# A change to a kernel

A Trainium2 kernel in Tile. Each change is traced through the code before it is run; then its result is given, and at the end why.

## The inputs

From the reference program:

~~~python
D_MODEL = 1024
BATCH = 1
SEQ = 512
DEPTH = 1
DEC_BATCH = 8
DEC_SEQ = 16
PAST_LEN = 1024
CHUNK = 64
N_MEM = 256
EPS = 1e-6
A_HEADS = 8
A_HEAD_DIM = 64
A_WIDTH = A_HEADS * A_HEAD_DIM
A_PAST_CHUNKS = 8
A_WINDOW = A_PAST_CHUNKS * CHUNK
A_BAND = A_WINDOW + CHUNK
A_MAX_REL = 128
A_N_REL = 2 * A_MAX_REL + 1
B_HEADS = 4
B_HEAD_DIM = 128
B_WIDTH = B_HEADS * B_HEAD_DIM
B_CONV = 4
C_HEADS = 16
C_HEAD_DIM = 64
C_INNER = C_HEADS * C_HEAD_DIM
C_GROUPS = 2
C_STATE = 128
C_XBC = C_INNER + 2 * C_GROUPS * C_STATE
C_CONV = 4
X_HEADS = 4
X_HEAD_DIM = D_MODEL // X_HEADS
D_FF = 2816
F_CONV = 3
IN_SPLITS = (3 * A_WIDTH, 3 * B_WIDTH, B_HEADS, B_HEADS, B_WIDTH, C_INNER, C_XBC, C_HEADS, 3 * D_MODEL)
N_IN = 3 * A_WIDTH + 3 * B_WIDTH + 2 * B_HEADS + B_WIDTH + C_INNER + C_XBC + C_HEADS + 3 * D_MODEL
kernel_name = 'hybrid_chunk_stream_encoder_step'
~~~

The reference program's inputs, by name, type and shape:

~~~text
x_prompt: float32 [1, 512, 1024]
x_sample: float32 [8, 16, 1024]
cache_attn_k: float32 [1, 8, 512, 8, 64]
cache_attn_v: float32 [1, 8, 512, 8, 64]
state_b_conv: float32 [1, 8, 3, 1536]
state_b_rec: float32 [1, 8, 4, 128, 128]
state_c_conv: float32 [1, 8, 3, 1536]
state_c_ssm: float32 [1, 8, 16, 64, 128]
state_ffn_conv: float32 [1, 8, 2, 2816]
cache_mem_k: float32 [1, 8, 256, 4, 256]
cache_mem_v: float32 [1, 8, 256, 4, 256]
mem_prompt: float32 [1, 256, 1024]
norm_mix: float32 [1, 1024]
w_in: float32 [1, 1024, 9240]
a_rel_bias: float32 [1, 257, 8]
b_conv_w: float32 [1, 4, 1536]
b_a_log: float32 [1, 4]
b_dt_bias: float32 [1, 4]
b_norm: float32 [1, 128]
c_conv_w: float32 [1, 4, 1536]
c_conv_b: float32 [1, 1536]
c_dt_bias: float32 [1, 16]
c_a_log: float32 [1, 16]
c_d: float32 [1, 16]
c_norm: float32 [1, 1024]
w_br_a: float32 [1, 512, 1024]
w_br_b: float32 [1, 512, 1024]
w_br_c: float32 [1, 1024, 1024]
w_out: float32 [1, 1024, 1024]
norm_x: float32 [1, 1024]
norm_mem: float32 [1, 1024]
wx_q: float32 [1, 1024, 1024]
wx_k: float32 [1, 1024, 1024]
wx_v: float32 [1, 1024, 1024]
wx_o: float32 [1, 1024, 1024]
norm_ffn: float32 [1, 1024]
w_up: float32 [1, 1024, 5632]
f_conv_w: float32 [1, 3, 2816]
f_conv_b: float32 [1, 2816]
w_down: float32 [1, 2816, 1024]
norm_final: float32 [1024]
~~~

## The kernel

This version passes the check below. Parts that the changes do not touch are left out, as marked.

~~~python
from contextlib import ExitStack
import concourse.bass as bass
import concourse.tile as tile
from concourse import mybir
from concourse.masks import make_identity
F32 = mybir.dt.float32
F32R = mybir.dt.float32r
I32 = mybir.dt.int32
AF = mybir.ActivationFunctionType
ALU = mybir.AluOpType
AX = mybir.AxisListType
PSUM = bass.MemoryType.PSUM
DRAM = bass.MemoryType.DRAM
P = 128
D = 1024
NK = 8
NT = 5
TOK = 640
HALF = 320
FF = 2816
NFF = 22
EPS = 1e-6
NEG = -3.0e38
FA, FS, FB, FC, FP, FX = 0.3, 0.85, 1.0, 1.8, 1.2, 0.5
NGA, NGB, NGC = 5, 2, 5
FN, FR = 2.5, 1.8
FBS, FCP, FCS = 1.2, 1.5, 1.5
NWS = 1
LS, LC, LX = 3, 3, 3
SEQ = (0, 1, 2, 4, 3)
LQ = 1
SKA = 3
MAGIC = float(0x5F3759DF)
NU = 41
NQ = 16
NW = 6
NS = 18
class Enc:
    def __init__(self, ctx, tc, I, O):
        self.tc, self.nc, self.I, self.O = tc, tc.nc, I, O
        e = ctx.enter_context
        self.cst = e(tc.tile_pool(name="cst", bufs=1))
        self.xp4 = e(tc.tile_pool(name="xp4", bufs=4))
        self.up = e(tc.tile_pool(name="up", bufs=NU))
        self.wp = e(tc.tile_pool(name="wp", bufs=NW))
        self.qp = e(tc.tile_pool(name="qp", bufs=NQ))
        self.xpp = e(tc.tile_pool(name="xpp", bufs=2))
        self.sm = e(tc.tile_pool(name="sm", bufs=NS))
        self.ps = e(tc.tile_pool(name="ps", bufs=2, space=PSUM))
        self.dr = e(tc.tile_pool(name="dr", bufs=1, space=DRAM))
        self.n = 0
        self.units, self.posts, self.ended, self.done, self.credit = [], [], [], set(), 0.0
    def nm(self, s):
        self.n += 1
        return f"{s}{self.n}"
    def U(self, s, dt=F32, shape=(P, TOK)):
        return self.up.tile(list(shape), dt, name=self.nm(s), tag="U")
    def Q(self, s):
        return self.qp.tile([P, P], F32, name=self.nm(s), tag="Q")
    def SM(self, s, shape, dt=F32):
        return self.sm.tile(list(shape), dt, name=self.nm(s), tag="sm")
    def C(self, s, shape, dt=F32):
        return self.cst.tile(list(shape), dt, name=s, tag=s)
    def PD(self, s):
        return self.ps.tile([P, 2, 512], F32, name=self.nm(s), tag="D", bufs=2)
    def PP(self, s):
        return self.ps.tile([P, 512], F32, name=self.nm(s), tag="P", bufs=4)
    def add(self, name, gen, after=()):
        self.units.append((name, gen, set(after)))
    def tick(self):
        self.posts = [p for p in self.posts if next(p[1], self) is not self]
        for name in [n for n in self.ended if all(p[0] != n for p in self.posts)]:
            self.ended.remove(name)
            self.done.add(name)
    def post(self, gen):
        if gen is not None and next(gen, self) is not self:
            self.posts.append((self.units[0][0] if self.units else None, gen))
    def step(self):
        if not self.units or not self.units[0][2] <= self.done:
            return None
        name, gen, _ = self.units[0]
        for us in gen:
            return us
        self.units.pop(0)
        if any(p[0] == name for p in self.posts):
            self.ended.append(name)
        else:
            self.done.add(name)
        return 0.0
    def pump(self, us):
        self.credit += us
        while self.credit > 0:
            c = self.step()
            if c is None:
                self.credit = 0.0
                break
            self.credit -= c
    def need(self, *names):
        for name in names:
            while name not in self.done:
                if self.step() is None:
                    assert name in self.ended, name
                    self.tick()
    def drive(self, gen, k=1.0):
        for us in gen:
            self.pump(us * k)
# ... lines 107 to 120 left out
    def fmj(self, wk, X, post, m=P, c=0, nm="fm", split=False):
# ... lines 122 to 124 left out
        X = X() if callable(X) else X
# ... lines 126 to 141 left out
        def part(pair, ps, ks):
            for j, t in enumerate(pair):
                for k in ks:
                    wh, wl = wk[k]
                    xh, xl = X[k]
                    s = slice((t - t0) * P, (t - t0 + 1) * P)
                    for p, (a, b) in enumerate(((xh, wh), (xl, wh), (xh, wl))):
                        self.mm(ps[:, j, :256], a[:, s], b,
                                start=(k == 0 and p == 0), stop=(k == n - 1 and p == 2))
                    if k % 2:
                        yield 0.64
# ... lines 153 to 167 left out
    def load2(self, out, in_):
        self.nc.sync.dma_start(out, in_)
    def mm(self, out, lhsT, rhs, start=True, stop=True):
        self.nc.tensor.matmul(out, lhsT=lhsT, rhs=rhs, start=start, stop=stop)
    def tr(self, out, in_):
        b = in_.base_partition() if callable(in_.base_partition) else in_.base_partition
        k = in_.shape[0]
        self.nc.tensor.transpose(out, in_, self.ident[b:b + k, b:b + k])
    def tt(self, out, a, b, op, eng=None):
        return (eng or self.nc.vector).tensor_tensor(out, a, b, op=op)
    def stt(self, out, a, s, b, op0, op1):
        self.nc.vector.scalar_tensor_tensor(out, a, s, b, op0=op0, op1=op1)
    def act(self, out, in_, f=AF.Copy, **kw):
        self.nc.scalar.activation(out, in_, f, **kw)
    def load(self, out, in_):
        return self.nc.sync.dma_start(out, in_)
    def store(self, out, in_):
        self.nc.scalar.dma_start(out, in_)
    def split(self, h, l, x, eng=None):
        self.act(h, x)
        self.tt(l, x, h.bitcast(F32), ALU.subtract, eng)
    def rsqrt(self, v_in, scale, eps, post=1.0):
        nc, n = self.nc, v_in.shape[1]
        v = self.SM("v", [P, n])
        yi = self.SM("yi", [P, n], I32)
        t = self.SM("t", [P, n])
        nc.vector.tensor_scalar(v, v_in, scale, eps, op0=ALU.mult, op1=ALU.add)
# ... lines 195 to 205 left out
        return y
    def sumsq(self, x, acc):
        n = x.shape[1]
        junk = self.Q("junk") if n <= P else self.U("junk", shape=(P, n))
        self.act(junk[:, :n], x, AF.Square, accum_out=acc)
    def weights(self, w, c0, width, k0, nk, engs=None, loose=False):
        per = 8 * P // width
        out = []
        for a in range(0, nk, per):
            n = min(per, nk - a)
            out += self.split_w(self.raw(w, c0, width, k0 + a, n), n, width, engs, loose)
        return out
    def raw(self, w, c0, width, k0, n):
        raw = self.wp.tile([P, 8 * P // width, width], F32, name=self.nm("raw"), tag="raw", bufs=2)
        src = w[k0 * P:(k0 + n) * P, c0:c0 + width]
        self.last_raw = self.load(raw[:, :n, :], src.rearrange("(k p) c -> p k c", p=P))
        return raw
    def split_w(self, raw, n, width, engs=None, loose=False):
        out = []
        half = raw.shape[1] // 2
        for b in range(0, n, half):
            m = min(half, n - b)
            h, l = ((self.U("w" + a, F32R, (P, half, width)) if loose else
                     self.wp.tile([P, half, width], F32R, name=self.nm("w" + a), tag="w" + a)) for a in "hl")
# ... lines 230 to 237 left out
    def ones(self, name):
        t = self.C(name, [P, P])
        self.nc.gpsimd.memset(t, 1.0)
        return t
    def keep(self, t, pattern, base, cm):
        v = t
        if len(pattern) == 2:
            v = t.rearrange("p (a b) -> p a b", b=pattern[1][1])
        self.nc.gpsimd.affine_select(out=v, in_=v, pattern=pattern, compare_op=ALU.is_ge, fill=0.0,
                                     base=base, channel_multiplier=cm)
    def block(self, t, b):
        self.keep(t, [[-b, P // b], [0, b]], 0, 1)
        self.keep(t, [[b, P // b], [0, b]], b - 1, -1)
# ... lines 251 to 292 left out
    def loads(self):
        I = self.I
# ... lines 295 to 323 left out
    def params(self):
        nc = self.nc
        self.vec = []
        for j, n in enumerate(self.nrows):
            ps = self.PP("vps")
            self.tr(ps[:, :n], self.rows.pop(0)[:n, :])
            o = self.C(f"vec{j}", [P, n])
            self.act(o, ps[:, :n], scale=0.5)
            self.vec.append(o)
        self.nega = self.C("nega", [P, 20])
        self.act(self.nega, self.hp[:, 20:40], AF.Exp)
        nc.vector.tensor_single_scalar(self.nega, self.nega, -1.0, op=ALU.mult)
    def vc(self, name, i):
        j, r = self.vcol[name]
        return self.vec[j][:, r + i:r + i + 1]
    def conv_states(self):
        self.cstate = {}
        while self.cs:
            key, nf, rows, f0, n, t = self.cs.pop(0)
            if f0 == 0:
                self.cstate[key] = self.C(f"st_{key}", [P, nf, rows])
            ps = self.PP("csp")
            for j in range(n):
                self.tr(ps[:, j * rows:(j + 1) * rows], t[:rows, j * P:(j + 1) * P])
            self.act(self.cstate[key][:, f0:f0 + n, :], ps[:, :n * rows].rearrange("p (a b) -> p a b", b=rows))
    def rel_table(self):
        self.relt = self.dr.tile([P, 8, 384], F32, name="relt")
        t = self.U("rel", shape=(8, 384))
        self.load(t[:, 127:384], self.I["a_rel_rev"])
        self.nc.vector.tensor_copy(t[:, 0:127], t[:, 127:128].broadcast_to([8, 127]))
        self.store(self.relt.rearrange("q h c -> h q c"), t.unsqueeze(1).broadcast_to([8, P, 384]))
    def rel_ap(self, h, nq, c0, n):
        return bass.AP(tensor=self.relt.tensor, offset=self.relt.offset + h * 384 + 127 + c0,
                       ap=[[8 * 384 - 1, nq], [1, n]])
    def grow(self, g):
        out = []
        for j in range(2):
            t = self.U("grow", shape=(P, 512))
            self.load(t, g[j * 512:(j + 1) * 512].partition_broadcast(P))
            out.append(t)
        return out
    def XT(self, nm):
        t = [[self.xp4.tile([P, 4, TOK], F32R, name=self.nm(nm + a), tag="X", bufs=4) for _ in range(2)] for a in "hl"]
        return t, [(t[0][k // 4][:, k % 4, :], t[1][k // 4][:, k % 4, :]) for k in range(NK)]
    def token_norm(self, xs):
        nc, n = self.nc, len(xs)
        ss = self.SM("ss", [P, 2, n])
        for i, x in enumerate(xs):
            for j in range(2):
                self.sumsq(x[j][:, :512], ss[:, j, i:i + 1])
        return self.inv_rms(ss)
    def inv_rms(self, ss):
# ... lines 376 to 389 left out
        for _ in range(3):
            self.tt(t, y, w, ALU.mult)
            self.tt(t, t, y, ALU.mult)
            self.stt(y, t, 1.5, y, ALU.add, ALU.mult)
        return y
    def norm_tile(self, x, r, g):
        for j in range(2):
            xn = self.U("xn", shape=(P, 512))
            self.stt(xn, x[j][:, :512], r, g[j], ALU.mult, ALU.mult)
            ps = self.PP("nps")
            for i in range(4):
                self.tr(ps[:, i * P:(i + 1) * P], xn[:, i * P:(i + 1) * P])
            yield j, ps.rearrange("p (a b) -> p a b", b=P)
    def norm_T(self, x, gain, to, groups=((0, 1), (2, 3), (4,))):
        (H, L), _ = to
        r = None
        for tiles, nxt in zip(groups, groups[1:] + (None,)):
            r = r or self.token_norm([x[t] for t in tiles])
            yield FR
            rn = self.token_norm([x[t] for t in nxt]) if nxt else None
            for i, t in enumerate(tiles):
                s = slice(t * P, (t + 1) * P)
                for j, ps in self.norm_tile(x[t], r[:, i:i + 1], gain):
                    self.act(H[j][:, :, s], ps)
                    self.tt(L[j][:, :, s], ps, H[j][:, :, s].bitcast(F32), ALU.subtract)
                    yield FR
            r = rn
    def load_x(self, t):
        src = self.I["x_prompt"][0, t * P:(t + 1) * P] if t < 4 else \
            self.I["x_sample"].rearrange("b s d -> (b s) d")
        out = []
        for j in range(2):
            x = self.U("x", shape=(P, 512))
            self.load(x, src[:, j * 512:(j + 1) * 512])
            out.append(x)
        return out
    def conv(self, ps, key, f, hist, taps, bias, lt):
        nc = self.nc
        step = hist + 16
        base = hist + 512
        xp = self.xpp.tile([P, 688], F32, name=self.nm("xp"), tag="xp")
        nc.gpsimd.memset(xp[:, :hist], 0.0)
        smp = xp[:, base:base + 8 * step].rearrange("p (b c) -> p b c", c=step)
        nc.vector.tensor_copy(smp[:, :, :hist], self.cstate[key][:, f, :].rearrange("p (b c) -> p b c", c=hist))
        self.act(xp[:, hist:hist + HALF], ps[:, 0, :HALF])
        self.act(xp[:, hist + HALF:base], ps[:, 1, :192])
        self.act(smp[:, :, hist:], ps[:, 1, 192:HALF].rearrange("p (b c) -> p b c", c=16))
        t, i, nb = lt
        nc.gpsimd.tensor_copy(t[:, i * hist:(i + 1) * hist], xp[:, 512:512 + hist])
        nc.gpsimd.tensor_copy(
            t[:, (nb + 8 * i) * hist:(nb + 8 * i + 8) * hist].rearrange("p (b c) -> p b c", c=hist),
            xp[:, 512 + step:512 + 9 * step].rearrange("p (b c) -> p b c", c=step)[:, :, :hist])
        n = base + 8 * step - hist
        acc = self.xpp.tile([P, 688], F32, name=self.nm("xc"), tag="xc")
        if bias is None:
            nc.vector.tensor_scalar(acc[:, :n], xp[:, :n], taps[0], None, op0=ALU.mult)
        else:
            nc.vector.tensor_scalar(acc[:, :n], xp[:, :n], taps[0], bias, op0=ALU.mult, op1=ALU.add)
        for i in range(1, hist + 1):
            self.stt(acc[:, :n], xp[:, i:i + n], taps[i], acc[:, :n], ALU.mult, ALU.add)
        return acc[:, :512], acc[:, base:base + 8 * step].rearrange("p (b c) -> p b c", c=step)[:, :, :16]
    def silu_conv(self, ps, key, f, hist, taps, bias, lt, nm):
        ap, as_ = self.conv(ps, key, f, hist, taps, bias, lt)
        o = self.U(nm)
        os = o[:, 512:].rearrange("p (b c) -> p b c", c=16)
        self.act(o[:, :512], ap, AF.Tanh)
        self.act(os, as_, AF.Tanh)
        self.stt(o[:, :512], o[:, :512], 1.0, ap, ALU.add, ALU.mult)
        self.stt(os, os, 1.0, as_, ALU.add, ALU.mult)
        return o
    def store_conv(self, lt, cols, hist, op, os):
        t, _, nb = lt
        pt = self.PP("cst")
        n = 9 * hist * nb
        (self.tr if n > 64 else lambda o, x: self.mm(o, x, self.ident))(pt[:n, :P], t[:, :n])
        o = self.Q("cso")
        self.act(o[:n, :], pt[:n, :P])
        s = os[0].rearrange("b i c -> (b i) c")
        for i, c in enumerate(cols):
            self.store(op[0, 0, :, c:c + P], o[i * hist:(i + 1) * hist, :])
            self.store(s[:, c:c + P], o[(nb + 8 * i) * hist:(nb + 8 * i + 8) * hist, :])
    def decays(self, X):
        nc = self.nc
        w = self.I["w_in"][0]
        raw = self.wp.tile([P, 8, 32], F32, name="rawd", tag="raw", bufs=2)
# ... lines 475 to 487 left out
        self.tick()
        sb = self.U("dsb")
        self.act(sb.rearrange("p (a b) -> p a b", a=2), ps[:, :, :HALF])
        self.post(self.decays_post(sb))
    def decays_post(self, sb):
        nc = self.nc
        yield
        raw_ = self.Q("draw")[:, :5 * 24].rearrange("p (a b) -> p a b", b=24)
        p1, p2 = self.tr5(lambda t: sb[:, t * P:(t + 1) * P])
        for o, p in ((raw_[:, 0:4, :], p1), (raw_[:, 4:5, :], p2[:, :P])):
            nc.vector.tensor_reduce(o, p.rearrange("p (t j c) -> p t c j", j=4, c=32)[:, :, 0:24, :], axis=AX.X, op=ALU.add)
        self.beta = self.C("beta", [P, NT, 4])
        self.act(self.beta, raw_[:, :, 0:4], AF.Tanh, scale=0.5)
        nc.vector.tensor_scalar(self.beta, self.beta, 0.5, 0.5, op0=ALU.mult, op1=ALU.add)
        x = self.Q("spx")[:, :5 * 20].rearrange("p (a b) -> p a b", b=20)
        bc = self.hp[:, 0:20].unsqueeze(1).broadcast_to([P, NT, 20])
        self.tt(x, raw_[:, :, 4:24], bc, ALU.add)
        e = self.Q("spe")[:, :5 * 20].rearrange("p (a b) -> p a b", b=20)
        self.stt(e, x, -1.0, x, ALU.mult, ALU.max)
        self.act(e, e, AF.Exp, scale=-1.0)
        s = self.Q("sps")[:, :5 * 20].rearrange("p (a b) -> p a b", b=20)
        nc.vector.tensor_single_scalar(s, e, 2.0, op=ALU.add)
# ... lines 510 to 515 left out
        for k in range(7, 0, -1):
            self.stt(p, p, 1.0 / (2 * k + 1), s2, ALU.add, ALU.mult)
        self.stt(p, p, 1.0, s, ALU.add, ALU.mult)
        nc.vector.tensor_single_scalar(x, x, 0.0, op=ALU.max)
        self.sp = self.C("sp", [P, NT, 20])
        self.stt(self.sp, p, 2.0, x, ALU.mult, ALU.add)
        self.g = self.C("g", [P, NT, 20])
        self.tt(self.g, self.sp, self.nega.unsqueeze(1).broadcast_to([P, NT, 20]), ALU.mult)
        yield
        yield
        pc = self.PP("pcum")
        gp = self.g[:, 0:4, :].rearrange("p a b -> p (a b)")
        gs = self.g[:, 4, :]
        self.mm(pc[:, 0:80], self.mi, gp)
        self.mm(pc[:, 80:100], self.mi_s, gs)
        self.mm(pc[:, 100:180], self.ms, gp)
        self.mm(pc[:, 180:200], self.ms_s, gs)
        self.mm(pc[:, 200:280], self.one, gp)
        gb = self.C("gb", [P, 8, 4])
        self.tt(gb, self.blkc.unsqueeze(2).broadcast_to([P, 8, 4]),
                gs[:, 0:4].unsqueeze(1).broadcast_to([P, 8, 4]), ALU.mult)
        self.mm(pc[:, 280:312], self.one, gb.rearrange("p a b -> p (a b)"))
        ex = self.C("dex", [P, 312])
        self.act(ex, pc[:, :312], AF.Exp)
        self.gc = self.C("gc", [P, NT, 20])
        nc.vector.tensor_copy(self.gc, pc[:, 0:100].rearrange("p (a b) -> p a b", b=20))
        self.egc = ex[:, 0:100].rearrange("p (a b) -> p a b", b=20)
        self.erem = ex[:, 100:200].rearrange("p (a b) -> p a b", b=20)
        self.etot = ex[:, 200:280].rearrange("p (a b) -> p a b", b=20)
        self.etot_s = ex[:, 280:312].rearrange("p (a b) -> p a b", b=4)
        self.negc = self.C("negc", [P, NT, 4])
        nc.vector.tensor_single_scalar(self.negc, self.egc[:, :, 0:4], -1.0, op=ALU.mult)
        self.kdsc = self.C("kdsc", [P, NT, 4])
        self.tt(self.kdsc, self.erem[:, :, 0:4], self.beta, ALU.mult)
        self.dt = self.sp[:, :, 4:20]
        yield
        p1 = self.PP("gct")
        self.tr(p1[:20 * NT, :P], self.gc.rearrange("p a b -> p (a b)"))
        self.act(sb[:20 * NT, :P], p1[:20 * NT, :P])
        self.gcd = self.dr.tile([NT, 20, P], F32, name="gcd")
        self.store(self.gcd.rearrange("t h c -> (t h) c"), sb[:20 * NT, :P])
    def decay(self, out, t, h, eng=None):
        c = self.gc[:, t, h:h + 1]
        (eng or self.nc.vector).tensor_scalar(out, out, c, c, op0=ALU.min, op1=ALU.subtract)
    def tr5(self, src, cols=None):
        p1, p2 = self.PP("t5a"), self.PP("t5b")
        for t in range(4):
            self.tr(p1[:, t * P:(t + 1) * P], src(t))
        self.tr(p2[:, :P], src(4))
        return p1, p2
    def gdn_dense(self, h, X):
        nc = self.nc
        w = self.I["w_in"][0]
        bc3 = lambda ap, n: ap.unsqueeze(2).broadcast_to([P, n, P])
        r5 = lambda t: t.rearrange("p (a b) -> p a b", b=P)
        res = self.RB[h] = {}
        lt = self.Q("lt")
        def post(kind):
            f = kind * 4 + h
            def run(ps):
                c = self.silu_conv(ps, "b", f, 3, [self.vc("bcw", i * 12 + f) for i in range(4)], None,
                                   (lt, kind, 3), "bc")
# ... lines 578 to 595 left out
                if kind == 0:
                    r = self.rsqrt(ss, 1.0, EPS)
                    sc = res["sc"] = self.SM("bsc", [P, 5, NT])
                    rq, rk = r[:, :NT], r[:, NT:]
                    self.stt(sc[:, 0, :], ss[:, NT:], EPS, rk, ALU.add, ALU.mult)
                    self.tt(sc[:, 1, :], rk, rk, ALU.mult)
                    self.tt(sc[:, 2, :], sc[:, 1, :], self.kdsc[:, :, h], ALU.mult)
                    self.tt(sc[:, 1, :], sc[:, 1, :], self.beta[:, :, h], ALU.mult)
                    nc.vector.tensor_single_scalar(sc[:, 3, :], rq, P ** -0.5, op=ALU.mult)
                    self.stt(sc[:, 4, :], rq, 1.0 / P ** 2, rq, ALU.mult, ALU.mult)
                if kind < 2:
                    return
                self.store_conv((lt, 0, 3), [j * 512 + h * P for j in range(3)], 3,
                                self.O["b_conv_prompt"], self.O["b_conv_sample"])
                sc = res["sc"]
                self.tt(r5(res["kd"]), r5(res["kd"]), bc3(sc[:, 2, :], NT), ALU.mult, nc.gpsimd)
                o = res["v"] = self.U("btm")
                self.tt(r5(o[:, :512]), r5(p1), bc3(sc[:, 0, 0:4], 4), ALU.mult)
                nc.vector.tensor_scalar(o[:, 512:], p2[:, :P], sc[:, 0, 4:5], None, op0=ALU.mult)
            return run
        def gate(ps):
            gs = self.U("gs")
            gv = gs.rearrange("p (a b) -> p a b", a=2)
            self.act(gv, ps[:, :, :HALF], AF.Tanh, scale=0.5)
            self.stt(gv, gv, 1.0, ps[:, :, :HALF], ALU.add, ALU.mult)
            res["gs"] = gs
        for kind in (1, 0, 2):
            f = kind * 4 + h
            yield from self.fmj(lambda: self.weights(w, 1536 + f * P, P, 0, NK), X, post(kind), nm="bps")
        yield from self.fmj(lambda: self.weights(w, 3080 + h * P, P, 0, NK), X, gate, nm="gps")
    def gdn_solve(self, h):
        nc = self.nc
        R = self.RB[h]
        gp = nc.vector
        r5 = lambda t: t.rearrange("p (a b) -> p a b", b=P)
        b4 = lambda m: m.unsqueeze(1).broadcast_to([P, 4, P])
        b5 = lambda m: m.unsqueeze(1).broadcast_to([P, NT, P])
        kT, qT, kqs = R["k"], R["q"], R["kqs"]
        qS = kqs[:, :, 1, :]
        t5 = lambda x, t: x[:, t * P:(t + 1) * P]
        kx = lambda t: t5(kT, t)
        qx = lambda t: t5(qT, t) if t < 4 else qS
        db = self.U("db")
        self.load(r5(db), self.gcd[:, h, :].partition_broadcast(P))
        yield FBS
        for t in range(NT):
            self.decay(t5(db, t), t, h)
        self.act(db, db, AF.Exp)
        yield FBS
        self.tt(r5(db), r5(db), R["sc"][:, 1, :].unsqueeze(2).broadcast_to([P, NT, P]), ALU.mult, gp)
        ai = self.U("ai")
        self.tt(r5(ai[:, :512]), r5(db[:, :512]), b4(self.mi), ALU.mult, gp)
        self.tt(ai[:, 512:], db[:, 512:], self.mi_s, ALU.mult, gp)
        def pair(lf, rf):
            p1, p2 = self.PP("pa"), self.PP("pb")
            for t in range(4):
                self.mm(t5(p1, t), lf(t), rf(t))
            self.mm(p2[:, :P], lf(4), rf(4))
            return p1, p2
        um = self.U("um")
        p1, p2 = pair(kx, kx)
        yield FBS
        self.tt(um[:, :512], p1, db[:, :512], ALU.mult)
        self.tt(um[:, 512:], p2[:, :P], db[:, 512:], ALU.mult)
        mt = ai
        p1, p2 = pair(kx, qx)
        yield FBS
        self.tt(mt[:, :512], p1, ai[:, :512], ALU.mult)
        self.tt(mt[:, 512:], p2[:, :P], ai[:, 512:], ALU.mult)
        dn = lambda m, n: m.unsqueeze(1).broadcast_to([P, n, 32])
        pk = self.U("pk", shape=(P, 4, NT, 32))
        Y, L, E, F = (pk[:, i] for i in range(4))
        for b in range(4):
            r = slice(32 * b, 32 * b + 32)
            (nc.vector.tensor_copy if b % 2 else self.act)(Y[r], r5(um)[r, :, 32 * b:32 * b + 32])
        nc.vector.transpose(L.rearrange("p a b -> p (a b)"), Y.rearrange("p a b -> p (a b)"))
        self.tt(E, Y, dn(self.lvl[0], NT), ALU.mult)
        self.tt(E, E, dn(self.idc, NT), ALU.add)
        Lf = self.U("L", shape=(P, 512))
        p1 = self.PP("t5a")
        for t in range(4):
            self.tr(t5(p1, t), t5(um, t))
        self.act(Lf, p1)
        def blocks(lf, rf, n):
            p = self.PP("pl")[:, :n * 32].rearrange("p (a b) -> p a b", b=32)
            for t in range(n):
                for b in range(4):
                    r = slice(32 * b, 32 * b + 32)
                    self.mm(p[r, t, :], lf[r, t, :], rf[r, t, :])
            return p
        yield FBS
        for i in range(1, 5):
            n = NT if i < 4 else 4
            nc.vector.transpose(F[:, :n].rearrange("p a b -> p (a b)"), E[:, :n].rearrange("p a b -> p (a b)"))
            self.tt(Y[:, :n], blocks(L, E, n), dn(self.lvl[i], n), ALU.mult)
            yield FBS / 2
            self.tt(E[:, :n], E[:, :n], blocks(F, Y, n), ALU.subtract)
            yield FBS / 2
        Ef = um
        self.tt(Ef.rearrange("p (t b c) -> p t b c", b=4, c=32), E.unsqueeze(2).broadcast_to([P, NT, 4, 32]),
                self.blk32.rearrange("p (b c) -> p b c", c=32).unsqueeze(1).broadcast_to([P, NT, 4, 32]), ALU.mult, gp)
        nc.vector.transpose(F[:, :4].rearrange("p a b -> p (a b)"), E[:, :4].rearrange("p a b -> p (a b)"))
        for n in (32, 64):
            w = lambda x: x.rearrange("p (t c) -> p t c", c=n)
            if n == 64:
                pt = self.PP("t5a")
                for t in range(4):
                    self.tr(t5(pt, t), t5(Ef, t))
                F = self.U("F", shape=(64, 4, 64))
                self.act(F, r5(pt)[:64, :, :64])
                Y = self.U("Y", shape=(64, 4, 64))
            tops = range(0, P, 2 * n)
# ... lines 708 to 712 left out
            for c in tops:
                (nc.vector.tensor_copy if c else self.act)(Y[c:c + n, :4], p1[c:c + n])
            yield FBS
            p1 = w(self.PP("pl")[:, :4 * n])
            for c in tops:
# ... lines 718 to 726 left out
        E = Ef
        R["E"], R["mt"] = E, mt
    def gdn_run(self, h):
        nc, I, O = self.nc, self.I, self.O
        gp = nc.vector
        r5 = lambda t: t.rearrange("p (a b) -> p a b", b=P)
        R = self.RB[h]
        E, mt, kT, qT, kqs, kd, v = (R[i] for i in ("E", "mt", "k", "q", "kqs", "kd", "v"))
        t5 = lambda x, t: x[:, t * P:(t + 1) * P]
        kx = lambda t: t5(kT, t)
        qx = lambda t: t5(qT, t)
        sb = [self.U("sb", shape=(P, 4, P)) for _ in range(2)]
# ... lines 739 to 742 left out
        for t in range(NT):
# ... lines 744 to 787 left out
            else:
                for j in range(2):
# ... lines 790 to 792 left out
                    self.tt(wm, wt.unsqueeze(1).broadcast_to([P, 4, P]),
                            self.blkc[:, 4 * j:4 * j + 4].unsqueeze(2).broadcast_to([P, 4, P]), ALU.mult, gp)
                    pu = self.PP("pu")
                    self.mm(pu, t5(kd, 4), wm.rearrange("p a b -> p (a b)"))
                    self.tt(sb[j], sb[j], pu.rearrange("p (a b) -> p a b", b=P), ALU.add)
                    self.store(O["b_rec_sample"][0, 4 * j:4 * j + 4, h].rearrange("b k v -> k b v"), sb[j])
            yield FB
        ss = self.SM("oss", [P, NT])
        for t in range(NT):
            self.sumsq(t5(o, t), ss[:, t:t + 1])
        sc = R["sc"]
        self.tt(ss, ss, sc[:, 4, :], ALU.mult)
        r = self.rsqrt(ss, 1.0, EPS)
        self.tt(r, r, sc[:, 3, :], ALU.mult)
        yield FB
        self.tt(r5(o), r5(o), r.unsqueeze(2).broadcast_to([P, NT, P]), ALU.mult, gp)
        p1, p2 = self.tr5(lambda t: t5(o, t))
        y = self.U("y")
        bn = self.vc("bn", 0)
        self.stt(y[:, :512], p1, bn, R["gs"][:, :512], ALU.mult, ALU.mult)
        self.stt(y[:, 512:], p2[:, :P], bn, R["gs"][:, 512:], ALU.mult, ALU.mult)
        self.YB[h] = y
    def ssd_dense(self, g, X):
# ... lines 816 to 839 left out
    def ssd_pre(self, g, t):
        nc = self.nc
        R = self.RC[g]
        B, Cc = R["B"], R["C"]
        t5 = lambda x, t: x[:, t * P:(t + 1) * P]
        r64 = lambda t: t.rearrange("p (a b) -> p a b", b=64)
        r128 = lambda t: t.rearrange("p (a b) -> p a b", b=P)
        h0 = 8 * g
        b64 = lambda a: a.unsqueeze(2).broadcast_to([P, 8, 64])
        smp = t == 4
        mi = self.mi_s if smp else self.mi
        gp = self.nc.gpsimd
        S = R[t] = {}
        mts = S["mts"] = []
        for q in range(2):
            dx = self.U("dx", shape=(P, 4, P))
            self.load(dx, self.gcd[t, 4 + h0 + 4 * q:8 + h0 + 4 * q, :].partition_broadcast(P))
            mts.append(dx)
        pcb = self.PP("pcb")
        self.mm(pcb[:, :P], t5(B, t), t5(Cc, t))
        cbm = self.Q("cbm")
        self.tt(cbm, pcb[:, :P], mi, ALU.mult)
        px = self.PP("px")
        for i in range(4):
            self.tr(t5(px, i), t5(R["xs"][i], t))
        y = S["y"] = self.U("yc", shape=(P, 512))
        self.act(y, px)
        yield FCP
        for q, dx in enumerate(mts):
            for i in range(4):
                self.decay(dx[:, i, :], t, 4 + h0 + 4 * q + i)
            self.act(dx, dx, AF.Exp)
        xdt = S["xdt"] = self.U("xdt", shape=(P, 512))
        self.tt(r64(xdt), r64(y), b64(self.dt[:, t, h0:h0 + 8]), ALU.mult)
        self.tt(r64(y), r64(y), b64(self.hp[:, 40 + h0:48 + h0]), ALU.mult, gp)
        xd = S["xd"] = self.U("xd", shape=(P, 512))
        self.tt(r64(xd), r64(xdt), b64(self.erem[:, t, 4 + h0:12 + h0]), ALU.mult, gp)
        yield FCP
        for q, dx in enumerate(mts):
            self.tt(dx, dx, cbm.unsqueeze(1).broadcast_to([P, 4, P]), ALU.mult, nc.vector)
        if smp:
            xh, xl = self.U("xdh", F32R, (P, 512)), self.U("xdl", F32R, (P, 512))
            self.split(xh, xl, xd, gp)
            b3 = self.U("b3", F32R, (96, 4, P))
            pb = self.PP("pb3")
            for r in range(0, 96, 32):
                for q in range(4):
                    self.mm(pb[r:r + 32, q * P:(q + 1) * P], B[:, 512 + 32 * q:544 + 32 * q], self.ident)
            pbv = pb.rearrange("p (a b) -> p a b", b=P)
            self.act(b3, pbv[:96])
            self.tt(b3[32:64], pbv[32:64], b3[32:64].bitcast(F32), ALU.subtract)
            yield FCP
            xs, bs = S["xs"], S["bs"] = [], []
            for q in range(4):
                xs.append(self.U("xs3", F32R, (96, 512)))
                for r, x in ((0, xh), (32, xh), (64, xl)):
                    self.store(xs[q][r:r + 32, :].bitcast(F32), x[32 * q:32 * q + 32, :].bitcast(F32))
            for i in range(2):
                bs.append(self.U("bs3", F32R, (96, 2, 2, P)))
                self.tt(bs[i], b3[:, 2 * i:2 * i + 2, :].bitcast(F32).unsqueeze(2).broadcast_to([96, 2, 2, P]),
                        self.par[:96, :].unsqueeze(1).unsqueeze(3).broadcast_to([96, 2, 2, P]), ALU.mult, gp)
        yield FCP
    def ssd_run(self, g, t):
        nc, O = self.nc, self.O
        gp = nc.vector
        R = self.RC[g]
        S, Cc, Bt = R[t], R["C"], R["Bt"]
        t5 = lambda x, t: x[:, t * P:(t + 1) * P]
        r64 = lambda t: t.rearrange("p (a b) -> p a b", b=64)
        r128 = lambda t: t.rearrange("p (a b) -> p a b", b=P)
        h0 = 8 * g
        b64 = lambda a: a.unsqueeze(2).broadcast_to([P, 8, 64])
        y, xd, xdt, mts = S["y"], S["xd"], S["xdt"], S["mts"]
        py = self.PP("py")
        for i in range(8):
            self.mm(py[:, i * 64:(i + 1) * 64], mts[i // 4][:, i % 4, :], xdt[:, i * 64:(i + 1) * 64])
        self.tt(y, y, py, ALU.add)
        yield FC
        eg = self.egc[:, t, 4 + h0:12 + h0]
        if t == 4:
            yield from self.ssd_sample(g, Cc, S["xs"], S["bs"], y, eg)
        else:
            hst = R.get("h")
            if t > 0:
                po = self.PP("pyo")
                self.mm(po, t5(Cc, t), hst)
                yo = self.U("yo", shape=(P, 512))
                self.tt(r64(yo), r64(po), b64(eg), ALU.mult)
                self.tt(y, y, yo, ALU.add, nc.gpsimd)
            pst = self.PP("pst")
            self.mm(pst, t5(Bt, t), xd)
            hn = self.U("hst", shape=(P, 512))
            if t == 0:
                self.act(hn, pst)
            else:
                self.tt(r64(hn), r64(hst), b64(self.etot[:, t, 4 + h0:12 + h0]), ALU.mult, gp)
                self.tt(hn, hn, pst, ALU.add)
            R["h"] = hn
            yield FC
        if t == 3:
            pf = self.PP("pf")
            for i in range(4):
                self.tr(t5(pf, i), t5(R["h"], i))
            hf = self.U("hf", shape=(P, 512))
            self.act(hf, pf)
            self.store(O["c_ssm_prompt"][0, 0, h0:h0 + 8].rearrange("(i a) p n -> (a p) i n", a=2), r128(hf))
        self.ys[g][t] = y
    def ssd_sample(self, g, Cc, xs, bs, y, eg):
        nc, I, O = self.nc, self.I, self.O
        gp = nc.vector
        h0 = 8 * g
        r64 = lambda t: t.rearrange("p (a b) -> p a b", b=64)
        b64 = lambda a: a.unsqueeze(2).broadcast_to([P, 8, 64])
        ep = self.PP("ep")
        gr = self.U("gr", shape=(P, 8, 64))
# ... lines 955 to 966 left out
        def fetch(q):
            scs.append([self.U("sc", shape=(P, 4, P)) for _ in range(2)])
            for j in range(2):
                self.load2(scs[-1][j], src[:, 2 * q + j])
# ... lines 971 to 1011 left out
            def cb(pair, ps):
                n = len(pair)
                zt = self.U("zt", shape=(P, 2, 256))
                self.act(zt[:, :n, :], ps[:, :n, :256], AF.Tanh, scale=0.5)
                self.stt(zt[:, :n, :], zt[:, :n, :], 1.0, ps[:, :n, :256], ALU.add, ALU.mult)
                for j, t in enumerate(pair):
                    yv = ys[t][:, q * 256:(q + 1) * 256]
                    self.tt(yv, yv, zt[:, j, :], ALU.mult)
                    self.act(zt[:, j, :], yv, AF.Square, accum_out=self.css[:, 2 * g + q, t:t + 1])
# ... lines 1021 to 1047 left out
    def gates(self, X, gcol, tgs, mts):
        w = self.I["w_in"][0]
        for mt in mts:
            def run(ps):
                tg = tgs[mt] = self.U("tg")
                self.act(tg.rearrange("p (a b) -> p a b", a=2), ps[:, :, :HALF], AF.Tanh, scale=0.5)
            yield from self.fmj(lambda: self.weights(w, gcol + mt * P, P, 0, NK), X, run, nm="gps")
    def branch(self, X, Y, wbr, gcol, tgs, first):
        ahead = max(len(tgs), 1)
        yield from self.gates(X, gcol, tgs, range(len(tgs), ahead))
        Y = Y()
# ... lines 1059 to 1061 left out
            def run(ps):
                tg = tgs.pop(mt)
                tv = tg.rearrange("p (a b) -> p a b", a=2)
                self.stt(tv, tv, 1.0, ps[:, :, :HALF], ALU.add, ALU.mult)
                if first:
                    self.m.append(tg)
                else:
                    self.tt(self.m[mt], self.m[mt], tg, ALU.add)
# ... lines 1070 to 1076 left out
    def halves(self, ys):
        out = []
        for y in ys:
            h, l = self.U("yh", F32R), self.U("yl", F32R)
            self.split(h, l, y)
            out.append((h, l))
        return out
    def attn_v(self, X, wks):
        O = self.O
        V = self.V = [self.U("V", shape=(P, 512)) for _ in range(NT)]
        for pair in ((0, 1), (2, 3), (4,)):
            for c in range(2):
                def cb(pair, ps):
                    for j, t in enumerate(pair):
                        self.act(V[t][:, c * 256:(c + 1) * 256], ps[:, j, :256])
                yield from self.tmj(lambda: wks[c], X, cb, tiles=pair)
            for t in pair:
                self.store(O["attn_v_prompt"][0, 0].rearrange("s h d -> s (h d)")[t * P:(t + 1) * P] if t < 4 else
                           O["attn_v_sample"][0].rearrange("b s h d -> (b s) (h d)"), V[t])
# ... lines 1096 to 1126 left out
    def softmax(self, e, n, negm, mask=None):
        nc = self.nc
        ss = self.SM("esum", [P, 1])
        self.act(e, e, AF.Exp, bias=negm, accum_out=ss)
        rs = self.SM("ers", [P, 1])
        nc.vector.reciprocal(rs, ss)
        nc.vector.tensor_scalar(e, e, rs, None, op0=ALU.mult)
    def prompt_bias(self, p):
        nc = self.nc
        out = []
        for h in range(2):
            b = self.U("bias", shape=(P, 512))
            self.load(b[:, 256:], self.rel_ap(2 * p + h, P, 0, 256))
            nc.gpsimd.tensor_copy(b[:, 0:256], b[:, 256:257].broadcast_to([P, 256]))
            nc.vector.memset(b[0:64, 448:512], NEG)
            out.append(b)
        return out
    def attn_prompt(self):
        nc = self.nc
        V = self.V
# ... lines 1147 to 1180 left out
        bias, pend = {0: self.bias0}, []
# ... lines 1182 to 1286 left out
    def add_proj(self, w, X, x, k0=0, nk=NK, nm="ap", tiles=range(NT), t0=0, engs=None, cols=range(4), last=None,
                 late=False):
        for c in cols:
            def cb(pair, ps):
                for j, t in enumerate(pair):
                    xv = x[t][c // 2][:, (c % 2) * 256:(c % 2) * 256 + 256]
                    self.tt(xv, xv, ps[:, j, :256], ALU.add)
            wk = self.weights(w, c * 256, 256, k0, nk, engs)
            yield from self.tmj(lambda: wk, X, cb, tiles=tiles, nm=nm, t0=t0, late=late and c == cols[0])
            if last:
                yield from self.tmj(lambda: wk, last, cb, tiles=(4,), nm=nm, t0=4)
            del wk
    def mem_norm(self):
        g = self.grow(self.I["norm_mem"][0])
        T = [[self.U("mT" + a, F32R, (P, 2, 256)) for _ in range(4)] for a in "hl"]
# ... lines 1302 to 1315 left out
    def mem_kv(self):
        I, O = self.I, self.O
        res = []
        for name, w in (("mem_k_prompt", I["wx_k"][0]), ("mem_v_prompt", I["wx_v"][0])):
            T = [[self.U("mkv", shape=(P, 512)) for _ in range(2)] for _ in range(2)]
# ... lines 1321 to 1323 left out
                def cb(pair, ps):
                    for j, t in enumerate(pair):
                        self.act(T[t][c // 2][:, (c % 2) * 256:(c % 2) * 256 + 256], ps[:, j, :256])
                        if c % 2:
                            x = T[t][c // 2]
                            self.store(dst[t * P:(t + 1) * P, (c // 2) * 512:(c // 2 + 1) * 512], x)
                            if name == "mem_v_prompt":
                                T[t][c // 2] = [self.U("mv", F32R, (P, 512)) for _ in range(2)]
                                self.split(*T[t][c // 2], x, self.nc.gpsimd)
# ... lines 1333 to 1335 left out
            if len(res) == 1:
                K = T
# ... lines 1338 to 1394 left out
    def cross_sample(self, b, q, OX, S):
# ... lines 1396 to 1401 left out
        R = {}
        def fetch(b):
            K = S["K", b] = []
            for kt in range(2):
                k = [self.U("xck", shape=(P, 512)) for _ in range(2)]
                for i in range(2):
                    self.load2(k[i], ck[b, kt][:, i * 512:(i + 1) * 512])
                K.append(k)
        def scores():
            if b == 0:
                fetch(0)
            K = S["K", b]
# ... lines 1414 to 1480 left out
    def ffn(self, x, X):
        I, O = self.I, self.O
        wu, wd = I["w_up"][0], I["w_down"][0]
        lt = None
        for f0, n in ((0, 8), (8, 8), (16, 6)):
            H = []
# ... lines 1487 to 1491 left out
                def gate(ps, f=f, lt=lt, nb=nb, s=s):
                    s.append(self.silu_conv(ps, "f", f, 2, [self.vc("fcw", i * NFF + f) for i in range(3)],
                                            self.vc("fcb", f), (lt, f % 4, nb), "fs"))
                    yield
                    if f % 4 == nb - 1:
                        self.store_conv((lt, 0, nb), [(f - f % 4 + i) * P for i in range(nb)], 2,
                                        O["ffn_conv_prompt"], O["ffn_conv_sample"])
                def up(ps, s=s):
                    t = s[0]
                    sv = t.rearrange("p (a b) -> p a b", a=2)
                    self.tt(sv, sv, ps[:, :, :HALF], ALU.mult)
                    h, l = self.U("hh", F32R), self.U("hl", F32R)
                    self.split(h, l, t)
                    H.append((h, l))
# ... lines 1506 to 1523 left out
                def cb(pair, ps):
                    for j, t in enumerate(pair):
                        xv = x[t][1][:, c * 256:(c + 1) * 256]
                        self.tt(xv, xv, ps[:, j, :256], ALU.add)
                        self.sumsq(xv, ss[:, 1 + c, t:t + 1])
# ... lines 1529 to 1536 left out
    def run(self):
        I = self.I
# ... lines 1539 to 1547 left out
        X = self.XT("xT")
# ... lines 1549 to 1554 left out
        X = X[1]
# ... lines 1556 to 1615 left out
        Y = []
# ... lines 1617 to 1619 left out
        M = []
# ... lines 1621 to 1631 left out
        _, X = to
        self.need("MK")
        q, qs = [], []
        def q_dense(f):
            def run(ps):
                h, l = self.U("xqh", F32R), self.U("xql", F32R)
                hv, lv = (t.rearrange("p (a b) -> p a b", a=2) for t in (h, l))
                if f % 4 == 0:
                    qs.append(self.U("xqs", shape=(P, 4, P)))
                self.act(hv, ps[:, :, :HALF], scale=0.0625)
                self.act(qs[-1][:, f % 4, :], ps[:, 1, HALF - P:HALF], scale=0.0625)
                self.stt(lv, ps[:, :, :HALF], 0.0625, hv.bitcast(F32), ALU.mult, ALU.subtract)
                q.append((h, l))
            yield from self.fmj(lambda: self.weights(I["wx_q"][0], f * P, P, 0, NK), X, run, nm="qps")
        for f in range(NK):
            self.add(f"q{f}", q_dense(f))
        _, OX = self.XT("ox")
        OS = [[self.U("os" + a, F32R, (P, 4, P)) for _ in range(2)] for a in "hl"]
        OS = [(OS[0][k // 4][:, k % 4, :], OS[1][k // 4][:, k % 4, :]) for k in range(NK)]
        S = {}
# ... lines 1652 to 1674 left out
        _, X = to
# ... lines 1676 to 1679 left out
_INS = ['x_prompt', 'x_sample', 'cache_attn_k', 'cache_attn_v', 'state_b_conv', 'state_b_rec', 'state_c_conv',
# ... lines 1681 to 1684 left out
_OUTS = [
# ... lines 1686 to 1696 left out
def build(tc, I, O):
    with ExitStack() as ctx:
        Enc(ctx, tc, I, O).run()
def kernel(**inputs):
# ... lines 1701 to 1709 left out
    for name in _INS:
        a = _np.ascontiguousarray(inputs[name])
        arrays[f"in_{name}_dram"] = a
        I[name] = nc.dram_tensor(f"in_{name}_dram", a.shape, _mybir.dt.from_np(a.dtype), kind="ExternalInput").ap()
    for i, (name, shape) in enumerate(_OUTS):
        O[name] = nc.dram_tensor(f"out_{i}_dram", shape, F32, kind="ExternalOutput").ap()
# ... lines 1716 to 1720 left out
~~~

## The check

Each version is built for the chip and then run in the instruction-level simulator with its race detector on. The run must end, and the outputs must be finite and agree with the reference within bounds. A version can fail by a data race, a semaphore race, a deadlock, NaN or inf, wrong values, a read of memory that it has not written, or a refusal by the build. The simulator fills memory that was never written with NaN and refuses most reads of bytes that still belong to an earlier tile. Tile gives a tile its slot at its first write; tiles of one tag take their slots in the order in which the code first writes them, while other ready work may be reordered; a deadlock over slots is found when the kernel is built.

## Change 1, to the kernel above

~~~diff
--- before.py
+++ after.py
@@ -537,8 +537,8 @@
         self.mm(pc[:, 280:312], self.one, gb.rearrange("p a b -> p (a b)"))
         ex = self.C("dex", [P, 312])
         self.act(ex, pc[:, :312], AF.Exp)
-        self.gc = self.C("gc", [P, NT, 20])
-        nc.vector.tensor_copy(self.gc, pc[:, 0:100].rearrange("p (a b) -> p a b", b=20))
+        self.ngc = self.C("ngc", [P, NT, 20])
+        nc.vector.tensor_single_scalar(self.ngc, pc[:, 0:100].rearrange("p (a b) -> p a b", b=20), -1.0, op=ALU.mult)
         self.egc = ex[:, 0:100].rearrange("p (a b) -> p a b", b=20)
         self.erem = ex[:, 100:200].rearrange("p (a b) -> p a b", b=20)
         self.etot = ex[:, 200:280].rearrange("p (a b) -> p a b", b=20)
@@ -550,13 +550,12 @@
         self.dt = self.sp[:, :, 4:20]
         yield
         p1 = self.PP("gct")
-        self.tr(p1[:20 * NT, :P], self.gc.rearrange("p a b -> p (a b)"))
-        self.act(sb[:20 * NT, :P], p1[:20 * NT, :P])
+        self.tr(p1[:20 * NT, :P], self.ngc.rearrange("p a b -> p (a b)"))
+        self.act(sb[:20 * NT, :P], p1[:20 * NT, :P], scale=-1.0)
         self.gcd = self.dr.tile([NT, 20, P], F32, name="gcd")
         self.store(self.gcd.rearrange("t h c -> (t h) c"), sb[:20 * NT, :P])
-    def decay(self, out, t, h, eng=None):
-        c = self.gc[:, t, h:h + 1]
-        (eng or self.nc.vector).tensor_scalar(out, out, c, c, op0=ALU.min, op1=ALU.subtract)
+    def decay(self, out, t, h):
+        self.act(out, out, AF.Exp, bias=self.ngc[:, t, h:h + 1])
     def tr5(self, src, cols=None):
         p1, p2 = self.PP("t5a"), self.PP("t5b")
         for t in range(4):
@@ -640,9 +639,8 @@
         yield FBS
         for t in range(NT):
             self.decay(t5(db, t), t, h)
-        self.act(db, db, AF.Exp)
         yield FBS
-        self.tt(r5(db), r5(db), R["sc"][:, 1, :].unsqueeze(2).broadcast_to([P, NT, P]), ALU.mult, gp)
+        self.stt(r5(db), r5(db), 1.0, R["sc"][:, 1, :].unsqueeze(2).broadcast_to([P, NT, P]), ALU.min, ALU.mult)
         ai = self.U("ai")
         self.tt(r5(ai[:, :512]), r5(db[:, :512]), b4(self.mi), ALU.mult, gp)
         self.tt(ai[:, 512:], db[:, 512:], self.mi_s, ALU.mult, gp)
@@ -868,7 +866,6 @@
         for q, dx in enumerate(mts):
             for i in range(4):
                 self.decay(dx[:, i, :], t, 4 + h0 + 4 * q + i)
-            self.act(dx, dx, AF.Exp)
         xdt = S["xdt"] = self.U("xdt", shape=(P, 512))
         self.tt(r64(xdt), r64(y), b64(self.dt[:, t, h0:h0 + 8]), ALU.mult)
         self.tt(r64(y), r64(y), b64(self.hp[:, 40 + h0:48 + h0]), ALU.mult, gp)
@@ -876,7 +873,7 @@
         self.tt(r64(xd), r64(xdt), b64(self.erem[:, t, 4 + h0:12 + h0]), ALU.mult, gp)
         yield FCP
         for q, dx in enumerate(mts):
-            self.tt(dx, dx, cbm.unsqueeze(1).broadcast_to([P, 4, P]), ALU.mult, nc.vector)
+            self.stt(dx, dx, 1.0, cbm.unsqueeze(1).broadcast_to([P, 4, P]), ALU.min, ALU.mult)
         if smp:
             xh, xl = self.U("xdh", F32R, (P, 512)), self.U("xdl", F32R, (P, 512))
             self.split(xh, xl, xd, gp)
~~~

### Trace

1. The diff, hunk by hunk.
 - Hunk 1 (`decays_post`): the cst tile `gc` [P,5,20] becomes `ngc`, same shape, holding minus `pc[:, 0:100]`. It touches PSUM tag P.
 - Hunk 2: the transpose takes `ngc`; the evacuation to `sb` gains `scale=-1.0`. `decay` turns from a VectorE `tensor_scalar` min/subtract into an in-place ScalarE Exp with `bias=self.ngc[:, t, h:h + 1]`, and loses `eng`.
 - Hunk 3 (`gdn_solve`): the full-tile Exp on `db` goes; the multiply by `sc[:, 1, :]` becomes `stt` with min 1.0 then mult.
 - Hunk 4 (`ssd_pre`): the Exp on `dx` goes.
 - Hunk 5: the multiply by `cbm` becomes `stt` with min 1.0 then mult.

2. Sign of the table in DRAM. `ngc = -pc[:, 0:100]`, so `p1` holds its transpose, -gc. `self.act(sb[:20 * NT, :P], p1[:20 * NT, :P], scale=-1.0)` is a Copy with an immediate scale, a form that `params` also uses with 0.5. So `sb` holds +gc and `gcd` keeps its old meaning. Row 20t+h of the flattened pair (t, h) matches `gcd.rearrange("t h c -> (t h) c")`. The sign is right.

3. Is the negation legal? Its input is one PSUM tensor of fp32, its output is SBUF fp32, and 100 elements match [P,5,20]. One PSUM tensor input is within VectorE's limit of one. `pc` is also read by the ScalarE Exp into `ex`, in the same bank. The Trainium skill makes two simultaneous readers of one bank × quadrant a collision, but both accesses are in one tile and Tile's bank dependencies serialise them, as they ordered the former copy. No new bank pair arises.

4. Who writes `ngc` before it is read? `decays_post` writes it in the stage before the one that writes `gcd`, and `gdn_solve` starts with `self.load(r5(db), self.gcd[:, h, :]...)`. A Python path that can name `self.gcd` has already set `self.ngc`. The RAW from VectorE to ScalarE is tracked per tile. Parts of `gdn_run`, `ssd_sample` and others are left out, so a leftover `self.gc` or a `decay(..., eng)` there cannot be seen; every printed use has been renamed.

5. Operand of the new Exp. `out` is `t5(db, t)`, [P,128], or `dx[:, i, :]`, [P,128], fp32 in SBUF. The bias is [P,1] fp32 in SBUF at element 20t+h. First trip t=0, h=0: element 0. Middle t=2, h=3: element 43. The call for C with the highest element has t=4, g=1, q=1, i=3: 4+8+4+3=19, element 99, the last of 100. All are inside the tile and 4-byte aligned.
 The ISA form is `func(scale*in + bias)`, so the value is exp(gc_j - gc_i), with j the free index and i the partition. That is the old difference, without the old min.

6. Do the two `stt` calls give the old values? Old: exp(min(gc_j, gc_i) - gc_i), which is min(exp(gc_j - gc_i), 1). New: min with 1.0 first, then times `sc` or `cbm`. Algebraically these agree. Shapes: `r5(db)` [P,5,128] against `sc` [P,5,1] broadcast to [P,5,128]; `dx` [P,4,128] against `cbm` broadcast to [P,4,128]. The second input has step 0, as before in `tt`. Both inputs start at partition 0, so the quadrant hazard does not apply. Rounding that lifts a diagonal slightly above 1 is cut by the min.

7. Slots and order. No U, Q or PSUM request is added or removed. `db` and `dx` are still first written by their loads, in the same code order. The cst total is unchanged, as `ngc` replaces `gc`. The removed Exps go with no hand-written wait. For t=0..4 the ScalarE Exps write disjoint quintiles of `db`, and the later `stt` reads all five, a tracked dependency. In `ssd_pre`, eight 128-wide Exps replace two 512-wide ones, and each `stt` reads its own `dx`. Nothing waits in a circle here.

8. How large does the exponent get before the min? g = `sp * nega` with `nega = -exp(...)`, so g is at most 0 and gc falls along a tile. `self.mm(pc[:, 0:80], self.mi, gp)` sums with the [P,P] mask over a 128-token prompt tile. For partition i and column j with j < i, gc_j - gc_i is minus the sum of g from j+1 to i, which is positive. The mask `mi`, or `cbm` already multiplied by `mi`, discards one triangle, but only after the Exp. So the Exp runs over all pairs, the growing triangle included.
 fp32 exp overflows above about 88.7. At i=127, j=0 the sum has 127 terms, so a mean |g| of 0.70 is enough. `sp` is a full softplus: x=0 gives 0.69, and a spread of x raises the mean. With decay coefficient 1 that stands at the edge; a coefficient of several passes it many times over. In the sample tile `mi_s` confines sums to a block, where the sums are shorter. The drawn `A_log` and bias are not printed, so the size is a probability, not a proof.

9. What follows an overflow? The ScalarE page gives +Inf for +Inf input, and a large finite x gives Inf in fp32. `ALU.min` with 1.0 turns Inf into 1.0 before any multiply, so no Inf times a mask zero is formed and no NaN arises. The outputs would stay finite and equal. But `db` and `dx` hold Inf between the Exp and the `stt`. The check names NaN or inf among its failures, and the printed text does not settle whether an infinity in an intermediate tile counts. The old code could not produce it: its min came before the Exp.

10. Weighing. Steps 2 to 7 show legal operands, the right sign, unchanged slots and tracked order. A failure by race, deadlock or wrong value has no line behind it. The one open point is step 8: the clamp has moved behind the exponential, and 128-token decay sums for 20 heads can plausibly exceed 88.7, which puts Inf into `dx` or `db`. If the simulator objects to non-finite instruction results, that is met first, at the first large-decay head. If the sums stay small or intermediates are tolerated, the version passes, with the `ALU.min` of the `stt` closing the riskiest access. The forecast leans slightly to an infinity on the way.

Verdict before the run: it produces NaN or inf (chance of passing: 44 in 100).

### Result

The version produced NaN or inf.

~~~text
NonfiniteError: dt.float32@dx1718_9132_set+384:[[512, 128], [1, 128]]_acted has 2 nonfinite elements, 0.01220703125%
~~~

## Trying a fix

Step 8 found it. `dx1718_9132` at +384, 128 columns of a 512-wide row, is `dx[:, 3, :]`; 2 of 16384 elements is the 0.0122%. The new Exp in `decay` set it off. `db` has the same slip. A bound of zero must precede both Exps.

~~~diff
--- before.py
+++ after.py
@@ -556,5 +556,5 @@
         self.store(self.gcd.rearrange("t h c -> (t h) c"), sb[:20 * NT, :P])
     def decay(self, out, t, h):
-        self.act(out, out, AF.Exp, bias=self.ngc[:, t, h:h + 1])
+        self.act(out, out, AF.Exp, scale=-1.0, bias=self.ngc[:, t, h:h + 1])
     def tr5(self, src, cols=None):
         p1, p2 = self.PP("t5a"), self.PP("t5b")
@@ -638,4 +638,5 @@
         self.load(r5(db), self.gcd[:, h, :].partition_broadcast(P))
         yield FBS
+        self.stt(r5(db), r5(db), -1.0, self.ngc[:, :, h].unsqueeze(2).broadcast_to([P, NT, P]), ALU.mult, ALU.max)
         for t in range(NT):
             self.decay(t5(db, t), t, h)
@@ -865,4 +866,6 @@
         yield FCP
         for q, dx in enumerate(mts):
+            self.stt(dx, dx, -1.0, self.ngc[:, t, 4 + h0 + 4 * q:8 + h0 + 4 * q].unsqueeze(2).broadcast_to([P, 4, P]),
+                     ALU.mult, ALU.max)
             for i in range(4):
                 self.decay(dx[:, i, :], t, 4 + h0 + 4 * q + i)
~~~

One `stt` per tile forms max(-gc_j, -gc_i); the Exp with scale -1.0 and bias -gc_i then sees min(gc_j, gc_i) - gc_i, never above zero. The subtraction stays in ScalarE's bias, and no tile is added. The strided `ngc` slices broadcast to the shapes of `db` and `dx`. The main risk is a left-out caller of `decay`, whose input would now need the negation; none is printed. Chance of passing: 91 in 100.

The patched version passed the check.

The run confirms that the Exps on `dx` and `db` do not overflow, and that every output stays within bounds; the patched version was not run on a chip. The patch cures the fault. It gives up a part of the change: one VectorE `stt` per tile again clamps before the Exps. The later `ALU.min` with 1.0 could go, as no exponent is now above zero. The sentence of the try that a bound of zero must precede both Exps is too strict: a bound that keeps the exponent below about 88.7 would keep the Exp finite, as long as the later `ALU.min` stays. The `db` hunk was not tested alone, and unseen callers of `decay` were a guess at left-out lines.

## Why change 1 failed

The deciding rule comes from the message: a non-finite ScalarE activation result fails this check, even if a later `ALU.min` would remove it. Before the change, `op0=ALU.min, op1=ALU.subtract` kept the exponent at or below zero ahead of the Exp, in the triangle that a mask discards too.

On a chip the failing version's `stt` takes min with 1.0 before any product, so an Inf would likely become 1.0 and only the checker object; that was not run.

The trace in hindsight. Step 8 decided it and holds: the Exp runs over the growing triangle before the clamp, and 88.7 / 127 gives 0.70 per term. It leaves out that `um` takes `db` with no `mi`; its later masks likely lie in `lvl` and in left-out lines, and this alters nothing about the Exp. Steps 4 and 8 rested on left-out lines: unseen uses of `self.gc`, and the form of `mi` and `mi_s`. The first result settles two doubts of steps 8 and 9: the sums exceed the limit for these inputs in at least one `dx`, and an infinity in an intermediate tile does count. The message does not name `db`, and the patched version clamps both. The patched version's pass showed no second fault.

To carry over. When a clamp is moved from before an Exp to after it, bound the exponent over every element computed, including those a mask discards later, because this check rejects a non-finite Exp result at the instruction that makes it.
